# A change to a kernel

A Trainium2 kernel in Tile. Each change is traced through the code before it is run; then its result is given, and at the end why.

## The inputs

From the reference program:

~~~python
D_MODEL = 1024
BATCH = 1
SEQ = 256
DEPTH = 1
HEAD_DIM = 64
DILATED_GROUPS = ((128, 1), (512, 4), (2048, 16))
N_DIL = len(DILATED_GROUPS)
HEADS_PER_GROUP = 8
N_ATTN_HEADS = N_DIL * HEADS_PER_GROUP
ATTN_WIDTH = N_ATTN_HEADS * HEAD_DIM
ATTN_OUT_WIDTH = HEADS_PER_GROUP * HEAD_DIM
ATTN_BLOCK = 128
N_REL_BUCKETS = 32
REL_MAX_DISTANCE = 2048
D_INNER = 2 * D_MODEL
SSM_HEAD_DIM = 64
N_SSM_HEADS = D_INNER // SSM_HEAD_DIM
N_SSM_GROUPS = 4
HEADS_PER_SSM_GROUP = N_SSM_HEADS // N_SSM_GROUPS
D_STATE = 128
CONV_WIDTH = 4
SSD_CHUNK = 128
XBC_WIDTH = D_INNER + 2 * N_SSM_GROUPS * D_STATE
N_BRANCHES = 2
D_FF = -(-8 * D_MODEL // (3 * 256)) * 256
IN_PROJ_WIDTH = 3 * ATTN_WIDTH + D_INNER + XBC_WIDTH + N_SSM_HEADS + N_BRANCHES * D_MODEL
EPS = 1e-6
DEPTH_2 = 4
GRID_W = 64
CTX_LEN = 256
N_MIXERS = 3
D_FF_2 = 4 * D_MODEL
GLA_HEADS = 4
GLA_KEY_DIM = D_MODEL // 2
GLA_VAL_DIM = D_MODEL
GLA_DK = GLA_KEY_DIM // GLA_HEADS
GLA_DV = GLA_VAL_DIM // GLA_HEADS
def setup_inputs(seed=0):
    out = dict(first_inputs(seed))
    for name, value in second_inputs(seed + 1).items():
        if name != "x":
            out[name + "_2"] = value
    return out
def setup_inputs(seed=0):
    import zlib
    import numpy as np
    out = dict(_drawn_inputs(seed))
    spreads = {}
    factors = {'norm1_w': 2.782,
     'conv_b': 3.427,
     'ssm_norm_w': 4.72,
     'norm2_w': 3.795,
     'g_norm_mix_2': 5.091,
     'g_norm_mlp_2': 3.401,
     'gla_b_g_2': 4.261,
     'gla_g_head_2': 8.0,
     'conv_b_pw1_2': 43.289,
     'conv_b_dw_2': 37.326,
     'conv_ln_g_2': 43.538,
     'conv_ln_b_2': 178.795,
     'conv_b_pw2_2': 64.0,
     'attn_g_q_2': 28.379,
     'attn_g_k_2': 25.991,
     'd_skip': 2.9}
    for name, (base, spread) in spreads.items():
        noise = np.random.default_rng([zlib.crc32(name.encode()), seed]).standard_normal(out[name].shape)
        drawn = base * np.exp(spread * noise) if base else spread * noise
        out[name] = __import__('jax').numpy.asarray(drawn.astype(out[name].dtype))
    for name, factor in factors.items():
        out[name] = (out[name] * factor).astype(out[name].dtype)
    return out
~~~

## The kernel

This version passes the check below. Parts that the changes do not touch are left out, as marked.

~~~python
import math
from contextlib import ExitStack
import numpy as np
import concourse.bass as bass
import concourse.tile as tile
from concourse import mybir
from concourse._compat import with_exitstack
FT = mybir.dt.float32
FR = mybir.dt.float32r
BF = mybir.dt.bfloat16
AF = mybir.ActivationFunctionType
OP = mybir.AluOpType
AX = mybir.AxisListType
P = 128
D = 1024
KD8 = D // P
S = 256
N_HEADS = 24
N_DIL = 3
DILS = (1, 4, 16)
HPG = 8
HD = 64
WIN = 128
N_BUCKETS = 32
REL_MAX = 2048
NEG = -1.0e30
BW = 384
SSM_H = 32
SSM_G = 4
NST = 128
D_FF = 2816
NFF = D_FF // P
EPS = 1e-6
DEPTH2 = 4
DFF2 = 4 * D
GLA_H = 4
RANK = 16
CHUNK = 64
CW = 31
CPAD = CW // 2
NQ = 6
O_Q, O_K, O_V, O_Z, O_X, O_B, O_C, O_DT, O_G = (
    0, 1536, 3072, 4608, 6656, 8704, 9216, 9728, 9760)
def _ar(a, b):
    return np.arange(a, b)
def _weights():
    u = []
    def cut(name, key, idx, rows, cols, kt, cw, tm=False):
        u.append((name, key, idx, rows, cols, kt, cw, tm))
# ... lines 50 to 103 left out
def _plan():
    plan, off = {}, 0
    for name, _, _, _, _, kt, cw, _ in _weights():
        plan.setdefault(name, []).append((off, kt, cw))
        off += P * kt * cw
    return plan, off
VECS = [("one", 1), ("eps", 1), ("onesrow", 1),
# ... lines 111 to 118 left out
NVEC = _o
ROWS = [("gh0", 256), ("gh1", 256), ("gq", 64), ("gqs", 64), ("gk", 64), ("gks", 64), ("c", 2048)]
# ... lines 121 to 124 left out
NROW = _o
CSTS = [("ident", 128), ("ones", 128), ("tri", 128), ("cumf", 128), ("cumb", 128), ("maskf", 128), ("maskb", 64),
# ... lines 127 to 131 left out
NCST = _o
def _constants():
    c = np.zeros((P, NCST), np.float32)
    def put(n, a):
        o, w = COFF[n]
        c[:, o:o + w] = a
# ... lines 138 to 168 left out
def _bucket(dist):
    half = N_BUCKETS // 2
    d_f = np.maximum(dist, 1).astype(np.float32)
    large = half + (np.log(d_f / np.float32(half)) / np.float32(math.log(REL_MAX / half))
                    * np.float32(N_BUCKETS - half)).astype(np.int32)
    return np.where(dist < half, dist, np.minimum(large, N_BUCKETS - 1))
def _layout(inp):
# ... lines 176 to 201 left out
    def put(n, a, rows=P):
        o, w = VOFF[n]
        vec[:rows, o:o + w] = a
# ... lines 205 to 207 left out
    ones = np.zeros((P, 1), np.float32)
    ones[RANK] = ones[32 + RANK] = 1.0
    put("onesrow", ones)
    put("norm1", fm(inp["norm1_w"][0]))
    put("norm2", fm(inp["norm2_w"][0]))
# ... lines 213 to 245 left out
    cst, hot = _constants()
    tok = lambda a: np.ascontiguousarray(a.T.reshape(KD8, P, S).transpose(1, 0, 2))
    x = inp["x"][0]
    wm = inp["w_mod_2"].reshape(4, D, 48, P).transpose(0, 2, 3, 1)
    return {"x": tok(x), "ctx": tok(inp["ctx_2"][0]), "wpk": wpk, "wmod": np.ascontiguousarray(wm),
            "vec": np.concatenate([vec, quad.reshape(P, -1)], 1), "row": row, "cst": cst, "hot": hot, "g2": g2}
class Ps:
    def __init__(self, t):
        self.t = t
        self.begun = set()
    def start(self, lo=0, hi=128):
        want = range(lo // 32, (hi + 31) // 32)
        new = [q for q in want if q not in self.begun]
        self.begun.update(new)
        assert len(new) in (0, len(want))
        return bool(new)
DIR = 6
NU, SHIFT = 3, (2, 5)
SSD = 2, 6, 8, 8
PO3, MI3 = 'hf', 1
WARM = 16, 12, 16, 24, 16
INI = (0, 2), (0, 2), (0, 4), (0, 4), (0, 0), (0, 0), (0, 0), (0, 0)
LNB, SUMS, LNG = 1, {6: (0, 1, 2, 3, 4, 5)}, (0xaa, 0xff)
FK, FA, FPE = 'k', 1, True
CACT = (1, 1), (0, 0), (0, 0)
WRAW, WHI, MRAW = 3, 5, 3
PEN = 0, 1, 1
MR, MATT = (1, 4, 1), 0
LQ, LV, PR, TS = 2, 2, 8, (0, 1, 2, 3)
MBE = 4, 0, 2, 0
MB1, MMLP, MEV, MGLA = 2, 0, 1, (0, 0, 0, 0, 8, 0, 0)
TAPS = [(2, 0, 11, 1)] + [(2, 0, 11, 0)] * 4 + [(2, 0, 11, 1), (4, 0, 5, 1), (6, 0, 1, 1)]
NCT, NDG, NUU = 4, 1, 1
LN, TH = "natural_log_exp_and_others", "exp_and_others"
SETS = {AF.Ln: (LN,), AF.Exp: (LN, TH), AF.Tanh: (TH,)}
@with_exitstack
def tile_blocks(ctx: ExitStack, tc: tile.TileContext, x, cx, wpk, wmod, vecd, rowd, cstd, hotd, g2d, out,
                stages=("b1", "l0", "l1", "l2", "l3")):
    nc = tc.nc
    plan, _ = _plan()
    PSUM = bass.MemoryType.PSUM
    V, A, T, G = nc.vector, nc.scalar, nc.tensor, nc.gpsimd
    glob = ctx.enter_context(tc.tile_pool(name="glob", bufs=1))
    ps_p = ctx.enter_context(tc.tile_pool(name="psum", bufs=1, space=PSUM))
    dr = ctx.enter_context(tc.tile_pool(name="dr", bufs=1, space=bass.MemoryType.DRAM))
    class Pool:
        def __init__(self, name, w=512):
            self.w = w
            self.cm = tc.tile_pool(name=name, bufs=1, reuse_waits="tile")
        def __enter__(self):
            self.p = self.cm.__enter__()
            self.n = {}
            return self
        def __exit__(self, *a):
            return self.cm.__exit__(*a)
        def tags(self, **n):
            self.n.update(n)
            return self
        def __call__(self, tag, shape, dt=FT, pad=None):
            return self.p.tile(shape, dt, name=tag, tag=tag, bufs=self.n[tag], padded_shape=pad)
    def ct(pool, n=512, tag="ct"):
        return pool(tag, [P, n], pad=[P, pool.w if tag == "ct" else n])
    def PL():
        return Ps(ps_p.tile([P, 512], FT, name="pl", tag="pl", bufs=3))
    def PA():
        return Ps(ps_p.tile([P, 512], FT, name="pa", tag="pa", bufs=5))
    def S0(n):
        return glob.tile([P, n], FT, name="s0", tag="s0", bufs=16, padded_shape=[P, 16])
    cst = glob.tile([P, COFF["cos"][0]], FT, name="cst")
    vec = glob.tile([P, NVEC], FT, name="vec")
    X = glob.tile([P, KD8, 512], FT, name="X")
    MOD = glob.tile([P, DEPTH2, 48, 2], FT, name="MOD")
    cs = glob.tile([P, 2, D], FT, name="cs")
    def vv(n, i=0, w=1):
        o = VOFF[n][0] + i
        return vec[:, o:o + w]
    def cc(n):
        o, w = COFF[n]
        return cst[:, o:o + w]
    ident, ones = cc("ident"), cc("ones")
    tab = {"cur": None, "load": None, "since": []}
    def order(a, b):
        tc.add_manual_dep(a, b.name, mybir.DependencyInfo(mybir.DependencyClass.NoSync, mybir.DependencyReason.DATA),
                          reason="table set")
    def act(out, in_, f, **kw):
        if f in SETS:
            if tab["cur"] not in SETS[f]:
                ld = A.preload_act_table_set(SETS[f][0]).ins
                for i in tab["since"]:
                    order(ld, i)
                tab.update(cur=SETS[f][0], load=ld, since=[])
            i = A.activation(out, in_, f, **kw).ins
            order(i, tab["load"])
            tab["since"].append(i)
        else:
            A.activation(out, in_, f, **kw)
    zero = glob.tile([P, P], BF, name="zero")
    V.memset(zero, 0.0)
    def warm(n, after=None):
        b = PA().t.rearrange("p (r i) -> p r i", r=4)
        for i in range(n):
            m = T.matmul(b, zero, zero[:, None, :].to_broadcast([P, 4, P]), start=True, stop=True).ins
            if after is not None:
                order(m, after)
    last_unit = [None]
    class Unit:
        def __init__(self, name, i, after=()):
            off, self.kt, self.cw = plan[name][i]
            n = self.kt * self.cw
            self.parts = []
            last_unit[0] = self
            for h in range(n // 1024):
                raw = glob.tile([P, 1024], FT, name="wraw", tag="wraw", bufs=WRAW)
                self.dma = nc.sync.dma_start(raw, bass.AP(tensor=wpk.tensor, offset=wpk.offset + off + h * 1024, ap=[[n, P], [1, 1024]])).ins
                hi = glob.tile([P, 1024], FR, name="whi", tag="whi", bufs=WHI)
                lo = glob.tile([P, 1024], FR, name="wlo", tag="wlo", bufs=WHI)
                i = A.copy(hi, raw).ins, V.tensor_tensor(lo, raw, hi, op=OP.subtract).ins
                for a, b in zip(i, after[h] if after and isinstance(after[0], tuple) else after):
                    if b is not None:
                        order(a, b)
                self.parts.append((hi, lo))
        def cols(self, o, n):
            hi, lo = self.parts[o // 1024]
            return hi[:, o % 1024:o % 1024 + n], lo[:, o % 1024:o % 1024 + n]
        def at(self, k, f):
            return self.cols((f * self.kt + k) * P, P)
        def row(self, k):
            return self.cols(k * self.cw, self.cw)
    def mm3(ps, o, a, b, stop):
        for i, (l, r) in enumerate(((a[0], b[0]), (a[0], b[1]), (a[1], b[0]))):
            T.matmul(o, l, r, start=ps.start(), stop=stop and i == 2)
    def split(src, hi, lo):
        A.copy(hi, src)
        return V.tensor_tensor(lo, src, hi, op=OP.subtract).ins
    class Acts:
        def __init__(self, n, tag):
            self.n, self.per, self.t, self.tag = n, 512 // n, {}, tag
        def at(self, k, c0=0, n=None):
            i = k // self.per
            if i not in self.t:
                self.t[i] = [glob.tile([P, self.per, self.n], FR, name=self.tag, tag=self.tag, bufs=16, padded_shape=[P, 512 // self.n, self.n])
                             for _ in range(2)]
            hi, lo = self.t[i]
            n = self.n if n is None else n
            return hi[:, k % self.per, c0:c0 + n], lo[:, k % self.per, c0:c0 + n]
    def H2():
        return glob.tile([P, 2, 256], FT, name="hA", tag="hA", bufs=16)
    def O2(shape, dt=FT):
        return glob.tile(shape, dt, name="oA", tag="oA", bufs=16)
    norm_end, hold = [], []
    def rstd_of(pool, ps, n, N, tag="ct"):
        y, vh, t, r = (ct(pool, N, tag) for _ in range(4))
        act(y, ps, AF.Ln, bias=vv("eps"), scale=1.0 / n)
        V.tensor_scalar(vh, ps, -0.5 / n, -0.5 * EPS, op0=OP.mult, op1=OP.add)
        act(y, y, AF.Exp, scale=-0.5)
        sq = A.activation(t, y, AF.Square).ins
        tab["since"].append(sq)
        V.tensor_tensor(t, t, vh, op=OP.mult)
        norm_end[:] = sq, V.scalar_tensor_tensor(r, t, 1.5, y, op0=OP.add, op1=OP.mult).ins
        return r
    def rstd_small(ss, n, w):
        y, vh, t, r = S0(w), S0(w), S0(w), S0(w)
        act(y, ss, AF.Ln, bias=vv("eps"), scale=1.0 / n)
        act(y, y, AF.Exp, scale=-0.5)
        V.tensor_scalar(vh, ss, -0.5 / n, -0.5 * EPS, op0=OP.mult, op1=OP.add)
        V.tensor_tensor(t, y, y, op=OP.mult)
        V.tensor_tensor(t, t, vh, op=OP.mult)
        V.scalar_tensor_tensor(r, t, 1.5, y, op0=OP.add, op1=OP.mult)
        return r
    def sumsq(pool, get, nk, N, pe=False, tag="ct", gain=None):
        acc = None
        ps = PA()
        for k in range(nk):
            q = ct(pool, N, tag)
            act(q, get(k), AF.Square, **({"scale": vv(gain, k)} if gain else {}))
            if pe:
                T.matmul(ps.t[:, :N], ones, q, start=k == 0, stop=k == nk - 1)
            elif k == nk - 1:
                if acc is not None:
                    T.matmul(ps.t[:, :N], ones, acc, start=True, stop=False)
                T.matmul(ps.t[:, :N], ones, q, start=acc is None, stop=True)
            elif acc is None:
                acc = q
            else:
                V.tensor_tensor(acc, acc, q, op=OP.add)
        return ps.t[:, :N]
    def norm_plain(pool, get, g, N, pe=False):
        r = rstd_of(pool, sumsq(pool, get, KD8, N, pe), D, N)
        warm(WARM[2])
        h = Acts(N, "hA")
        for k in range(KD8):
            f = ct(pool, N)
            V.scalar_tensor_tensor(f, get(k), vv(g, k), r, op0=OP.mult, op1=OP.mult)
            last = split(f, *h.at(k))
        hold[:] = [last]
        return h
    mod_state = {"i": 0, "after": None, "pool": None}
    mod_layers = [l for l in range(DEPTH2) if f"l{l}" in stages]
    def mod_step():
# ... lines 445 to 447 left out
        ld = nc.sync.dma_start(raw, wmod[l, f]).ins
        if mod_state["after"] is not None and i < MR[0]:
            order(ld, mod_state["after"])
        for s in range(2):
            m = V.scalar_tensor_tensor(pool("mj", [P, D], BF), raw, 0.5, cs[:, s], op0=OP.mult, op1=OP.mult,
# ... lines 453 to 460 left out
    def mod_steps(l, n):
        while n and l in mod_layers and mod_state["i"] < 48 * mod_layers.index(l) + 48:
            mod_step()
            n -= 1
    def mod_until(l, q):
        while mod_state["i"] < 48 * mod_layers.index(l) + q // 2 * 16 + 16:
            mod_step()
    def mod_in(pool, n):
        mod_state["pool"] = pool.tags(mr=n, mj=1)
    def residual(ps, k, gate, N):
        for s in range(N // 256):
            c = slice(s * 256, s * 256 + 256)
            V.scalar_tensor_tensor(X[:, k, c], ps[:, c], gate(k, s), X[:, k, c], op0=OP.mult, op1=OP.add)
    def fm2(name, i, a, outer="f", after=()):
        w = Unit(name, i, after)
        ps = PL()
        order_ = [(k, f) for k in range(w.kt) for f in range(2)]
        if outer == "f":
            order_.sort(key=lambda x: x[1])
        for k, f in order_:
            mm3(ps, ps.t[:, f * 256:f * 256 + 256], w.at(k, f), a.at(k), k == w.kt - 1 and f == 1)
        return ps.t.rearrange("p (f t) -> p f t", f=2)
    def head_bias(pool):
        ud = dr.tile([24, P, BW], FT, name="ud")
        wide = []
        for g in range(N_DIL):
# ... lines 487 to 493 left out
            rows = dr.tile([HPG, BW], FT, name=f"rows{g}")
            nc.scalar.dma_start(rows, u)
            wide.append((ud[g * HPG:(g + 1) * HPG], rows))
        def spread(after):
            for dst, rows in wide:
                i = nc.scalar.dma_start(dst, rows[:, None, :].to_broadcast([HPG, P, BW])).ins
                order(i, after)
        return ud, spread
    def decays(pool, h):
        w = Unit("dt", 0)
        ps = PL()
        for k in range(KD8):
            mm3(ps, ps.t[:, :256], w.at(k, 0), h.at(k), k == KD8 - 1)
        xd = glob.tile([32, 256], FT, name="xd")
        act(xd, ps.t[0:32, :256], AF.Identity, bias=vec[0:32, VOFF["dt_bias"][0]:VOFF["dt_bias"][0] + 1])
        tmv = glob.tile([P, 128], FT, name="tmv")
        lad = dr.tile([32, 256], FT, name="lad")
        return (lambda p: decay_sums(p, xd, lad, tmv), lad,
                tmv[:, 0:64].rearrange("p (c h) -> p c h", c=2), tmv[:, 64:128].rearrange("p (c h) -> p c h", c=2))
# ... lines 513 to 516 left out
        V.tensor_scalar(den, e, 2.0, None, op0=OP.add)
        V.reciprocal(den, den)
        V.tensor_tensor(z, e, den, op=OP.mult)
        V.tensor_tensor(z2, z, z, op=OP.mult)
# ... lines 521 to 524 left out
        V.tensor_tensor(pol, pol, z, op=OP.mult)
        V.scalar_tensor_tensor(e, xd, 0.0, pol, op0=OP.max, op1=OP.add)
# ... lines 527 to 533 left out
        ps = PA()
# ... lines 535 to 538 left out
    def attention(pool, h, ud, spread, ab, late):
# ... lines 540 to 550 left out
        def proj(name, dst, i):
            ps = fm2(name, i, h)
            t = O2([P, 2, 256]) if name == "q" else pool(name, [P, 2, 256])
            A.copy(t, ps)
            dst.append(t)
# ... lines 556 to 563 left out
        def load_bias(hh):
            bt = bts[hh] = pool("bt", [P, 3, 256])
            row = ud[hh]
            nc.gpsimd.dma_start(bt, bass.AP(tensor=row.tensor, offset=row.offset + 128, ap=[[BW - 1, P], [HPG * P * BW, 3], [1, 256]]))
        def logits(hh, qb):
# ... lines 569 to 574 left out
            L = pool("L1", [P, 768]) if qb else pool("L0", [P, 384])
# ... lines 576 to 586 left out
        def soft(L):
            nm, dn = S0(1), S0(1)
            V.tensor_reduce(nm, L, axis=AX.X, op=OP.max, negate=True)
            act(L, L, AF.Exp, bias=nm, accum_out=dn)
            V.reciprocal(dn, dn)
            V.tensor_scalar(L, L, dn, None, op0=OP.mult)
        def values(hh, qb, L):
# ... lines 594 to 598 left out
            PT = pool("P1", [P, 768]) if qb else pool("P0", [P, 384])
# ... lines 600 to 617 left out
        for n, (hh, qb) in enumerate(its):
# ... lines 619 to 624 left out
            L = logits(hh, qb)
# ... lines 626 to 631 left out
    def ssd(pool, h, lad, dt_tm, la_tm, ys):
        pool.tags(la=SSD[0], m=SSD[1], ct=SSD[2], c1=SSD[3], raw=2)
        c1 = lambda: ct(pool, 256, "c1")
        cw = glob.tile([P, 120], FT, name="cw")
# ... lines 636 to 650 left out
        for g in range(SSM_G):
# ... lines 652 to 690 left out
            pt = PA()
            T.matmul(pt.t, btm[:, 0, :], xde, start=True, stop=True)
            st = ct(pool)
            A.copy(st, pt.t)
            yg = [pool("ct", [P, 2, 256]) for _ in range(2)]
            for i in range(2):
# ... lines 697 to 699 left out
                M = []
                for c in range(2):
# ... lines 702 to 706 left out
                    V.tensor_tensor(m, m, btm[:, 1 + c, None, :].to_broadcast([P, 4, P]), op=OP.mult)
                    M.append(m)
                py = PA()
                for f in range(2):
                    for a in range(2):
                        j = f * 2 + a
                        x_ = slice((i * 4 + j) * HD, (i * 4 + j + 1) * HD)
                        o = py.t[a * 64:a * 64 + 64, f * 256:f * 256 + 256]
                        T.matmul(o[:, 0:P], xdt[0][:, x_], M[0][:, j, :], start=py.start(a * 64, a * 64 + 64), stop=False)
                        T.matmul(o[:, P:256], xdt[1][:, x_], M[1][:, j, :], start=False, stop=False)
                        T.matmul(o[:, P:256], st[:, x_], Ce[:, j, :], start=False, stop=f == 1)
                for f in range(2):
                    V.scalar_tensor_tensor(yg[i][:, f, :], xs[i][:, f, :], vv("d_skip", g * 4 + i * 2 + f),
                                           py.t[:, f * 256:f * 256 + 256], op0=OP.mult, op1=OP.add)
                V.scalar_tensor_tensor(yg[i], yg[i], 0.5, zt[i], op0=OP.mult, op1=OP.mult)
            rs = rstd_of(pool, sumsq(pool, lambda k: yg[k // 2][:, k % 2, :], 4, 256, tag="c1"), 512, 256, "c1")
            for f in range(4):
                t = c1()
                V.scalar_tensor_tensor(t, yg[f // 2][:, f % 2, :], vv("ssm_norm", g * 4 + f), rs, op0=OP.mult, op1=OP.mult)
                split(t, *ys.at(g * 4 + f))
    def open_nt():
        nt[0] = ctx.enter_context(Pool("nt", 256)).tags(ct=8)
    def block1(early, final):
        with Pool("b1a") as pool:
            pool.tags(ct=10, hot=3, u=3)
            h = norm_plain(pool, lambda k: X[:, k, 0:256], "norm1", 256)
            ud, spread = head_bias(pool)
            late, lad, dt_tm, la_tm = decays(pool, h)
        ab = Acts(256, "oA")
        with Pool("b1b") as pool:
            attention(pool, h, ud, spread, ab, late)
        with Pool("b1c") as pool:
            mg = [X[:, 2 * i:2 * i + 2, 256:512] for i in range(4)]
            w = None
            for i in range(4):
# ... lines 742 to 749 left out
                V.scalar_tensor_tensor(mg[i], mg[i], 1.0, pb.t.rearrange("p (f t) -> p f t", f=2), op0=OP.add, op1=OP.mult)
            ys = Acts(256, "oA")
            ssd(pool, h, lad, dt_tm, la_tm, ys)
        with Pool("b1e") as pool:
            pool.tags(ct=4)
            mod_in(pool, MBE[0])
            sgs = []
            for i in range(4):
                ps = fm2("g1", i, h)
                sg = pool("ct", [P, 2, 256])
                act(sg, ps, AF.Tanh, scale=0.5)
                sgs.append(sg)
                mod_steps(0, MBE[1])
            mh = Acts(256, "hA")
            for i in range(4):
                sg = sgs[i]
# ... lines 766 to 785 left out
        with Pool("b1d", 256) as pool:
# ... lines 787 to 791 left out
            def ffo(i, a):
                w = Unit("fo", i)
                for f in range(8):
                    b = acc[f // 2]
                    for k in range(2):
                        mm3(b, b.t[:, (f % 2) * 256:(f % 2) * 256 + 256], w.at(k, f), a.at(k),
                            i == NFF // 2 - 1 and k == 1 and f % 2 == 1)
            for i in range(NFF // 2):
                a = Acts(256, "oA")
                for j in range(2):
                    ps = fm2("fi", 2 * i + j, h, "f" if i or j else FK, norm_end if FA and j and not i else ())
                    sg = ct(pool, 256)
                    act(sg, ps[:, 0, :], AF.Tanh, scale=0.5)
                    V.scalar_tensor_tensor(sg, sg, 1.0, ps[:, 0, :], op0=OP.add, op1=OP.mult)
                    V.scalar_tensor_tensor(sg, ps[:, 1, :], 0.5, sg, op0=OP.mult, op1=OP.mult)
                    split(sg, *a.at(j))
                if prev is not None:
                    ffo(i - 1, prev)
                    mod_steps(0, MB1)
# ... lines 811 to 813 left out
            for i in range(4):
                V.tensor_tensor(X[:, 2 * i:2 * i + 2, 0:256], acc[i].t.rearrange("p (f t) -> p f t", f=2),
                                X[:, 2 * i:2 * i + 2, 0:256], op=OP.add)
            s1 = sumsq(pool, lat, KD8, 256)
            s2 = sumsq(pool, lat, KD8, 256, True, gain="final")
            final(rstd_of(nt[0], s1, D, 256), s2)
    def norm_stats(pool, gm, s, pre, pe):
        c = slice(s * 256, s * 256 + 256)
        get = lambda k: X[:, k, c]
        if not pre:
            return rstd_of(pool, sumsq(pool, get, KD8, 256, pe), D, 256), lambda k: gm[:, 2 * k + s:2 * k + s + 1]
        gain, rs, s2 = pre
        t, r = ct(pool, 256), ct(pool, 256)
        act(t, rs, AF.Square)
        V.tensor_tensor(t, s2, t, op=OP.mult)
        r2 = rstd_of(pool, t, D, 256)
        V.tensor_tensor(r, r2, rs, op=OP.mult)
        gg = S0(8)
        o = VOFF[gain][0]
        V.tensor_tensor(gg, gm.rearrange("p (k s) -> p k s", s=2)[:, :, s], vec[:, o:o + 8], op=OP.mult)
        return r, lambda k: gg[:, k:k + 1]
    def norm_mod(pool, l, part, stats, s, h, pre=None):
        c = slice(s * 256, s * 256 + 256)
        r, g = stats
        for k in range(KD8):
            f = ct(pool, 256)
            hi, lo = h.at(k, s * 256, 256)
            sh = MOD[:, l, part * 24 + k, s:s + 1]
            V.scalar_tensor_tensor(f, X[:, k, c], g(k), r, op0=OP.mult, op1=OP.mult)
            act(hi, f, AF.Identity, bias=sh)
            V.scalar_tensor_tensor(lo, f, sh, hi, op0=OP.add, op1=OP.subtract)
        for k in range(KD8 if pre else 0):
            V.scalar_tensor_tensor(X[:, k, c], X[:, k, c], vv(pre[0], k), pre[1], op0=OP.mult, op1=OP.mult)
    class Norm:
        def __init__(self, l, part, N):
            self.l, self.part, self.h, self.gm = l, part, Acts(N, "hA"), None
        def stats(self, s, pool, pre=None):
            if self.gm is None:
                self.gm = S0(16)
                o = VOFF["g_mlp" if self.part else "g_mix"][0] + self.l * 8
                V.scalar_tensor_tensor(self.gm.rearrange("p (k s) -> p k s", s=2), MOD[:, self.l, self.part * 24 + 8:self.part * 24 + 16, :], 1.0,
                                       vec[:, o:o + 8, None].to_broadcast([P, 8, 2]), op0=OP.add, op1=OP.mult)
            st = norm_stats(pool, self.gm, s, pre, PEN[s if self.h.n == 512 else 2])
            if self.h.n == 256:
                warm(WARM[1])
            return lambda: norm_mod(pool, self.l, self.part, st, s, self.h, pre)
        def __call__(self, s, pool=None):
            self.stats(s, pool or nt[0])()
    nt = [None]
    def lin(name, i, h, N, bank=PL, after=()):
        w = Unit(name, i, after)
        for f in range(2):
            ps = bank()
            n = N[f] if isinstance(N, tuple) else N
            for k in range(w.kt):
                mm3(ps, ps.t[:, :n], w.at(k, f), h.at(k, 0, n), k == w.kt - 1)
            yield f, ps.t[:, :n]
    def stag(ws, h, s, outer, fs=(0, 1), bank=PL):
        ps = [bank() for _ in ws]
        order_ = [(k, i, j) for k in range(ws[0].kt) for i in range(len(ws)) for j in range(len(fs))]
        if outer == "f":
            order_.sort(key=lambda x: x[1:])
        elif outer == "h":
            order_.sort(key=lambda x: (x[0] > 5, *x[1:]))
        for k, i, j in order_:
            w, b = ws[i], ps[i]
            mm3(b, b.t[:, j * 256:j * 256 + 256], w.at(k, fs[j]), h.at(k, s * 256, 256), k == w.kt - 1 and j == len(fs) - 1)
        return [b.t for b in ps]
    def res1(ps, k, g, l, s):
        c = slice(s * 256, s * 256 + 256)
        V.scalar_tensor_tensor(X[:, k, c], ps, MOD[:, l, g + k, s:s + 1], X[:, k, c], op0=OP.mult, op1=OP.add)
    def project_out(l, name, h, N, hook, stagger=False):
        mod_until(l, 4)
        if stagger:
            ws = [Unit(name, i, stagger[2 * i:2 * i + 2]) for i in (0, 1)]
            for s in range(2):
                for i, ps in enumerate(stag(ws, h, s, "kf"[s])):
                    for f in range(2):
                        res1(ps[:, f * 256:f * 256 + 256], 2 * i + f, 16, l, s)
        for i in range(0 if stagger or N == 256 else 2):
            for f, ps in lin(name, i, h, N):
                for s in range(2):
                    res1(ps[:, s * 256:s * 256 + 256], 2 * i + f, 16, l, s)
        if N == 512:
            ws = [Unit(name, i, stagger[2 * i:2 * i + 2] if stagger else ()) for i in (2, 3)]
            for s in range(2):
                for i, ps in enumerate(stag(ws, h, s, "f")):
                    for f in range(2):
                        res1(ps[:, f * 256:f * 256 + 256], 4 + 2 * i + f, 16, l, s)
                hook(s)
        else:
            for p in range(2):
                ws = [Unit(name, 2 * p + i) for i in range(2)]
                for i, ps in enumerate(stag(ws, h, 0, PO3[p])):
                    for f in range(2):
                        res1(ps[:, f * 256:f * 256 + 256], 4 * p + 2 * i + f, 16, l, 0)
            hook(0)
    def mlp(l, N, h, hook):
        with Pool(f"mlp{l}") as pool:
            mod_in(pool, MR[1])
            mlp_in(l, N, h, hook, pool.tags(ct=8))
    def mlp_in(l, N, h, hook, pool):
        def square(ps, n):
            r, m = ct(pool, n), ct(pool, n)
            act(r, ps, AF.Relu)
            V.scalar_tensor_tensor(m, ps, 0.0, r, op0=OP.max, op1=OP.mult)
            return m
        def into(s):
            a = Acts(N, "oA")
            if s == 0 and N == 512:
                ws = [Unit(f"l{l}mi", i) for i in range(2)]
                for t in range(2):
                    for i, ps in enumerate(stag(ws, h, t, "kf"[t])):
                        m = square(ps, 512)
                        for f in range(2):
                            split(m[:, f * 256:f * 256 + 256], *a.at(2 * i + f, t * 256, 256))
                return a
            for i in range(2):
                for f, ps in lin(f"l{l}mi", 2 * s + i, h, N, after=norm_end[:] if MI3 and i and not s else ()):
                    split(square(ps, N), *a.at(2 * i + f))
            return a
        def outof(s, a):
            if s == 7 and N == 512:
                ws = [Unit(f"l{l}mo", 2 * s + c) for c in range(2)]
                for t in range(2):
                    for c in range(2):
                        for f2 in range(2):
                            ps, = stag(ws[c:c + 1], a, t, "f", (2 * f2, 2 * f2 + 1), PA)
                            for f in range(2):
                                res1(ps[:, f * 256:f * 256 + 256], c * 4 + f2 * 2 + f, 40, l, t)
                    hook(t)
                return
            for c in range(2):
                w = Unit(f"l{l}mo", 2 * s + c)
                for f in range(4):
                    ps = PA()
                    for k in range(4):
                        mm3(ps, ps.t[:, :N], w.at(k, f), a.at(k), k == 3)
                    if s >= MMLP and (c * 4 + f) % MEV == 0:
                        mod_steps(l + 1, 1)
                    for t in range(N // 256):
                        res1(ps.t[:, t * 256:t * 256 + 256], c * 4 + f, 40, l, t)
                if s == 7:
                    nc.sync.dma_start(out[:, c * 4:c * 4 + 4], X[:, c * 4:c * 4 + 4, 0:out.shape[2]])
        prev = None
        for s in range(8):
            a = into(s)
            if prev is not None:
                outof(s - 1, prev)
            prev = a
        hook(None)
        outof(7, prev)
    def gla(l, last, h, streams, hook, pending):
        with Pool(f"gla{l}") as pool:
            mod_in(pool, MR[2])
            gla_in(l, last, h, streams, hook, pending, pool.tags(q=2, k=2, v=3, sr=3, ct=8, st=5, gh=1))
    def gla_in(l, last, h, streams, hook, pending, pool):
        j = l // 3
        mods = lambda i: mod_steps(l, MGLA[i])
        NO = 256 if last else 512
        nt_ = NO // P
        gh = pool("gh", [P, 256])
        nc.sync.dma_start(gh, bass.AP(tensor=rowd.tensor, offset=rowd.offset + ROFF[f"gh{j}"][0], ap=[[0, P], [1, 256]]))
        V.tensor_scalar(gh, gh, 0.5, None, op0=OP.mult)
# ... lines 978 to 980 left out
        def qk_put(q, kk, f, ps, c):
            if f == 0:
                A.activation(q[:, c], ps, AF.Copy, scale=128.0 ** -0.5)
            else:
                A.copy(kk[:, c], ps)
        def qk(hd):
            q, kk = pool("q", [P, NO], pad=[P, 512]), pool("k", [P, 512])
            for f, ps in lin(f"l{l}qk", hd, h, (NO, 512)):
                qk_put(q, kk, f, ps, slice(0, ps.shape[1]))
            return q, kk
        def tokens(w, t2):
            ps = PL()
            for t in range(2):
                for k in range(KD8):
                    mm3(ps, ps.t[:, t * 256:t * 256 + 256], h.at(k, (t2 + t) * P, P), w.row(k), k == KD8 - 1 and t == 1)
            return ps.t
        def put_v(p):
            v = pool("v", [P, 2, 256])
            A.copy(v.rearrange("p t e -> p (t e)"), p)
            return v
        def put_r(p):
            o = pool("sr", [P, 2, 256])
            o2 = o.rearrange("p t e -> p (t e)")
            act(o2, p, AF.Tanh, scale=0.5)
            V.scalar_tensor_tensor(o2, o2, 1.0, p, op0=OP.add, op1=OP.mult)
            V.tensor_tensor(o, o, gh[:, None, :].to_broadcast([P, 2, 256]), op=OP.mult)
            return o
# ... lines 1008 to 1010 left out
        for s in streams:
            c = slice(s * 256, s * 256 + 256)
            fs = (1,) if last and s else (0, 1)
            ps, = stag([wq], h, s, "k" if s == streams[0] else "f", fs)
            for i, f in enumerate(fs):
                qk_put(*nxt, f, ps[:, i * 256:i * 256 + 256], c)
            ps = PL()
            for k in range(KD8):
                mm3(ps, ps.t[:, 0:256], wg.at(k, 0), h.at(k, s * 256, 256), k == KD8 - 1)
            act(h1[:, c], ps.t[0:64, 0:256], AF.Identity, bias=vec[0:64, VOFF["onesrow"][0]:VOFF["onesrow"][0] + 1])
# ... lines 1021 to 1024 left out
        for hd in range(GLA_H):
            for d in range(2):
# ... lines 1027 to 1031 left out
                m = gates[hd, d] = glob.tile([P, 512], FT, name="oA", tag="oA", bufs=16)
# ... lines 1033 to 1049 left out
    def gla_head(l, hd, nt_, pool, q, kk, v, sr, gates, om, next_qk, mods):
# ... lines 1051 to 1054 left out
        mid, last = [], []
# ... lines 1056 to 1109 left out
        def add(t, l_, r_):
            todo[t] -= 1
            o = 1 - t % 2
            T.matmul(at(t), l_, r_, start=pos[t // 2].start(), stop=todo[t] == 0 and todo[t - t % 2 + o] == 0)
# ... lines 1114 to 1153 left out
        return nxt
    def conformer(l, h, hook):
        with Pool(f"conv{l}") as pool:
            conformer_in(l, h, hook, pool.tags(ct=NCT, u=NU, acc=8, hw=1, dg=NDG, wq=1, half=1, U=NUU, D4=1))
    def conformer_in(l, h, hook, pool):
        N = 512
# ... lines 1160 to 1164 left out
        UW = 512 + 3 * CPAD
# ... lines 1166 to 1174 left out
        acc, last7 = [], []
        at = lambda k: acc[k]
        def glu(i, pa, pg, dst, ns):
            n = ns * 256
            sg, av = ct(pool, n), ct(pool, n)
            act(sg, pg, AF.Tanh, bias=bg[:, i:i + 1], scale=0.5)
            act(av, pa, AF.Identity, bias=vv("b_pw1", i))
            V.scalar_tensor_tensor(dst, sg.rearrange("p (s t) -> p s t", s=ns), 1.0,
                                   av.rearrange("p (s t) -> p s t", s=ns), op0=OP.add, op1=OP.mult)
# ... lines 1184 to 1187 left out
        def taps(i):
# ... lines 1189 to 1192 left out
            if nq:
                L = 256 + CPAD + 256 + 4 * (nq - 1)
                U = pool("U", [P, 4, L], pad=[P, 4, 512 + CPAD + 4 * (NQ - 1)])
# ... lines 1196 to 1231 left out
        pd, p2, part, summed = [], [], [], []
        def shift():
            pm_ = PA().t
            for k in range(SHIFT[0]):
                T.matmul(pm_, ones, at(k), start=k == 0, stop=k == SHIFT[0] - 1)
            A.activation(sh, pm_, AF.Copy, scale=-1.0 / (SHIFT[0] * P))
# ... lines 1238 to 1287 left out
        ds, rs, ends = [], [], []
        def stats(s):
            d, q = ct(nt[0], 256), ct(nt[0], 256)
            A.activation(d, pd[0][:, cs_[s]], AF.Copy, scale=1.0 / D)
            act(q, d, AF.Square)
            V.scalar_tensor_tensor(q, p2[0][:, cs_[s]], 1.0 / D, q, op0=OP.mult, op1=OP.subtract)
            rs.append(rstd_of(pool, q, 1, 256))
            ends.extend(norm_end)
            ds.append(d)
# ... lines 1297 to 1312 left out
        at_ = None, *last7, *ends
        project_out(l, f"l{l}p2", u2, N, hook, [tuple(at_[j] for j in x) for x in INI])
    def gqa(l, h, hook):
        N = 512
        with Pool(f"gqa{l}") as pool:
            pool.tags(k=4, v=2, rope=1, g4=1, cs=1)
            qf = [[O2([P, 512], FR) for _ in range(2)] for _ in range(8)]
            kf = [[pool("k", [P, 512], FR) for _ in range(2)] for _ in range(2)]
            vt = [pool("v", [P, 2, 256]) for _ in range(2)]
            with Pool(f"gqp{l}") as p2:
                gqa_project(l, h, pool, p2.tags(ct=7), qf, kf, vt)
            om = Acts(N, "oA")
            with Pool(f"gqs{l}") as p2:
                gqa_attend(p2.tags(pr=PR, PT=4), qf, kf, vt, om)
            project_out(l, f"l{l}o", om, N, hook)
    def gqa_project(l, h, pool, p2, qf, kf, vt):
        rope = pool("rope", [P, 2, 2, 128])
# ... lines 1330 to 1339 left out
        def heads(src, i, s):
            hh = lambda: p2("ct", [P, 2, 4, 64])
            f3 = lambda a: a.rearrange("p t h e -> p (t h) e")
            s3 = src.rearrange("p (h e) -> p h e", h=8)
            sq, xn = hh(), hh()
            act(f3(sq), s3, AF.Square)
            ss = S0(8)
            V.tensor_reduce(ss, f3(sq), axis=AX.X, op=OP.add)
            rs = rstd_small(ss, 64, 8)
            V.tensor_tensor(f3(xn), s3, rs[:, :, None].to_broadcast([P, 8, 64]), op=OP.mult)
            if s == 0:
                o, y = hh(), hh()
                C, R = (rope[:, i, c, :].rearrange("p (t e) -> p t e", t=2)[:, :, None, :] for c in range(2))
                V.tensor_tensor(o, xn, C.to_broadcast([P, 2, 4, 64]), op=OP.mult)
                V.tensor_tensor(y[:, :, :, 0:32], xn[:, :, :, 32:64], R[:, :, :, 0:32].to_broadcast([P, 2, 4, 32]), op=OP.mult)
                V.tensor_tensor(y[:, :, :, 32:64], xn[:, :, :, 0:32], R[:, :, :, 32:64].to_broadcast([P, 2, 4, 32]), op=OP.mult)
                V.tensor_tensor(o, o, y, op=OP.add)
                return o
            V.tensor_tensor(f3(xn), f3(xn), g4[:, i * 128:i * 128 + 64][:, None, :].to_broadcast([P, 8, 64]), op=OP.mult)
            return xn
        def part(w, c, s):
            ps = PL()
            for t in range(2):
                for k in range(KD8):
                    mm3(ps, ps.t[:, t * 256:t * 256 + 256], h.at(k, (2 * s + t) * P, P), w.row(k), k == KD8 - 1 and t == 1)
            if c == 5:
                A.copy(vt[s].rearrange("p t e -> p (t e)"), ps.t)
                return
            return heads(ps.t, c // 4, s).rearrange("p t h e -> p t (h e)")
        def turn(o, c, s):
            pt = PA()
            for f in range(2):
                for t in range(2):
                    T.transpose(pt.t[:, f * 256 + t * P:f * 256 + t * P + P], o[:, t, f * P:f * P + P], ident)
            for f in range(2):
                dst = kf[f] if c == 4 else qf[c * 2 + f]
                split(pt.t[:, f * 256:f * 256 + 256], *(d[:, s * 256:s * 256 + 256] for d in dst))
        ws = {c: Unit(f"l{l}qkv", c) for c in (4, 5)}
        todo = []
        for c, s in [(4, 0), (5, 0), (4, 1), (5, 1)] + [(c, s) for c in range(4) for s in range(2)]:
            if c not in ws:
                ws[c] = Unit(f"l{l}qkv", c)
            o = part(ws[c], c, s)
            if len(todo) == 2:
                turn(*todo.pop(0))
            if o is not None:
                todo.append((o, c, s))
        warm(WARM[4])
        for x_ in todo:
            turn(*x_)
    def gqa_attend(pool, qf, kf, vt, om):
        PTs, pos = {}, {}
        def logits(ft, t):
            nk, k0 = (512, 0) if t < 2 else (256, 256)
            ps = [PA() for _ in range(2)]
            q = [[x[a * 64:a * 64 + 64, t * P:t * P + P] for x in qf[ft]] for a in range(2)]
            k = [[x[a * 64:a * 64 + 64, k0:k0 + nk] for x in kf[ft // 4]] for a in range(2)]
            for i, (l, r) in enumerate(((0, 0), (0, 1), (1, 0))):
                for a in range(2):
                    T.matmul(ps[a].t[:, :nk], q[a][l], k[a][r], start=i == 0, stop=i == 2)
            return [b.t[:, :nk] for b in ps]
        def soft(pss):
            nm, dn = S0(2), S0(2)
            out = []
            for a, ps in enumerate(pss):
                V.tensor_reduce(nm[:, a:a + 1], ps, axis=AX.X, op=OP.max, negate=True)
                pr = pool("pr", [P, ps.shape[1]], pad=[P, 512])
                act(pr, ps, AF.Exp, bias=nm[:, a:a + 1], accum_out=dn[:, a:a + 1])
                out.append(pr)
            V.reciprocal(dn, dn)
            for a, pr in enumerate(out):
                G.tensor_scalar(pr, pr, dn[:, a:a + 1], None, op0=OP.mult)
            return out
        def values(ft, t, prs):
            nk = prs[0].shape[1]
            for a, pr in enumerate(prs):
# ... lines 1416 to 1419 left out
                PT = PTs[ft, a] if t < 2 else PTs[ft, a][1]
# ... lines 1421 to 1425 left out
        def final(ft):
            po = PA()
            for c, nb in ((0, 4), (1, 2)):
                for b in range(nb):
                    for a in range(2):
                        r0 = a * 64
                        vc = (2 * (ft // 4) + a) * 64
                        kb = b if c == 0 else 2 + b
                        T.matmul(po.t[r0:r0 + 64, c * 256:c * 256 + 256], vt[kb // 2][:, kb % 2, vc:vc + 64], PTs[ft, a][c][:, b, :],
                                 start=po.start(r0, r0 + 64), stop=c == 1 and b == nb - 1)
            split(po.t, *om.at(ft))
        its = [(ft, t) for ft in range(8) for t in TS]
        lq = [logits(*it) for it in its[:LQ]]
        prev = []
        def rest():
            it = prev.pop(0)
            values(*it)
            if it[1] == TS[-1]:
                final(it[0])
# ... lines 1445 to 1455 left out
    if "b1" in stages:
        for k in range(0, KD8, 2):
            (nc.scalar if k % 4 else nc.sync).dma_start(X[:, k:k + 2, 0:256], x[:, k:k + 2])
    else:
# ... lines 1460 to 1462 left out
    def conditions(th_):
        o = ROFF["c"][0]
        nc.scalar.dma_start(cs.rearrange("p s d -> p (s d)"), bass.AP(tensor=rowd.tensor, offset=rowd.offset + o, ap=[[0, P], [1, 2 * D]]))
        for s in range(2):
            for i in range(2):
                c, th = cs[:, s, i * 512:i * 512 + 512], th_()
                act(th, c, AF.Tanh, scale=0.5)
                V.scalar_tensor_tensor(c, th, 1.0, c, op0=OP.add, op1=OP.mult)
    layers = [l for l in range(DEPTH2) if f"l{l}" in stages]
    nxt = Norm(layers[0], 0, 512) if layers else None
    def early(pool):
        if nxt:
            mod_until(layers[0], 1)
            nxt(1, pool)
    pending = []
    def final(rs, s2):
        if nxt:
            pending.append(nxt.stats(0, nt[0], ("final", rs, s2)))
        else:
            for k in range(KD8):
                V.scalar_tensor_tensor(X[:, k, 0:256], X[:, k, 0:256], vv("final", k), rs, op0=OP.mult, op1=OP.mult)
    if "b1" in stages:
        block1(early, final)
    else:
        conditions(lambda: O2([P, 512]))
        nc.scalar.dma_start(X[:, :, 256:512], cx)
        open_nt()
    if layers:
        if "b1" not in stages:
            with Pool("mods") as pool:
                mod_in(pool, 4)
                mod_until(layers[0], 5)
            nxt(1)
            nxt(0)
    for i, l in enumerate(layers):
        last = l == DEPTH2 - 1
        mid = Norm(l, 1, 256 if last else 512)
        if l % 3 == 0:
            gla(l, last, nxt.h, (1, 0) if i == 0 else (0, 1), mid, pending)
        elif l % 3 == 1:
            conformer(l, nxt.h, mid)
        else:
            gqa(l, nxt.h, mid)
        if i + 1 < len(layers):
            after = Norm(layers[i + 1], 0, 512)
            def hook(s, l2=layers[i + 1], n=after):
                if s is None:
                    mod_until(l2, 1)
                else:
                    n(s)
        else:
            after, hook = None, lambda s: None
        mlp(l, 256 if last else 512, mid.h, hook)
        nxt = after
    if f"l{DEPTH2 - 1}" not in stages:
        nc.sync.dma_start(out, X[:, :, 0:out.shape[2]])
_ORDER = ["x", "ctx", "wpk", "wmod", "vec", "row", "cst", "hot", "g2"]
def kernel(**inputs):
    import concourse.bacc as _bacc
    import concourse.tile as _tile
    from concourse.bass_utils import run_bass_kernel_spmd as _run
    lay = _layout({k: np.asarray(v) for k, v in inputs.items()})
    nc = _bacc.Bacc("TRN2", target_bir_lowering=False, num_devices=1)
    arrays, args = {}, []
    for n in _ORDER:
        a = np.ascontiguousarray(lay[n])
        arrays[f"in_{n}_dram"] = a
        args.append(nc.dram_tensor(f"in_{n}_dram", a.shape, mybir.dt.from_np(a.dtype), kind="ExternalInput").ap())
    args.append(nc.dram_tensor("out_0_dram", (P, KD8, S), FT, kind="ExternalOutput").ap())
# ... lines 1532 to 1537 left out
~~~

## The check

Each version is built for the chip and then run in the instruction-level simulator with its race detector on. The run must end, and the outputs must be finite and agree with the reference within bounds. A version can fail by a data race, a semaphore race, a deadlock, NaN or inf, wrong values, a read of memory that it has not written, or a refusal by the build. The simulator fills memory that was never written with NaN and refuses most reads of bytes that still belong to an earlier tile. Tile gives a tile its slot at its first write; tiles of one tag take their slots in the order in which the code first writes them, while other ready work may be reordered; a deadlock over slots is found when the kernel is built. The race detector takes semaphore waits and drains, with what follows from them, as order. Queue order serves between TensorE's matmuls and transposes, except in the row-tile case below; on another engine it does not order a compute instruction's write after an earlier compute instruction's read, whatever the distance. It also counts as data races, when nothing orders them, two engines on one PSUM bank and 32-partition quadrant, reads included; two matmuls from different row tiles of one tiling mode into one bank and quadrant; and two Pool instructions in which different Q7 cores both read or both write the same 16 partitions, the cores being counted from each operand's start partition. A wait on an engine's compute instruction covers its earlier compute instructions. Most reads of SBUF or PSUM bytes last written under another tensor's name are refused, padding included.

## Change 1, to the kernel above

~~~diff
--- before.py
+++ after.py
@@ -260,6 +260,7 @@
         assert len(new) in (0, len(want))
         return bool(new)
 DIR = 6
+LATE = 8
 NU, SHIFT = 3, (2, 5)
 SSD = 2, 6, 8, 8
 PO3, MI3 = 'hf', 1
@@ -393,8 +394,10 @@
     def O2(shape, dt=FT):
         return glob.tile(shape, dt, name="oA", tag="oA", bufs=16)
     norm_end, hold = [], []
-    def rstd_of(pool, ps, n, N, tag="ct"):
-        y, vh, t, r = (ct(pool, N, tag) for _ in range(4))
+    def rstd_of(pool, ps, n, N, tag="ct", r=None):
+        y, vh, t = (ct(pool, N, tag) for _ in range(3))
+        if r is None:
+            r = ct(pool, N, tag)
         act(y, ps, AF.Ln, bias=vv("eps"), scale=1.0 / n)
         V.tensor_scalar(vh, ps, -0.5 / n, -0.5 * EPS, op0=OP.mult, op1=OP.add)
         act(y, y, AF.Exp, scale=-0.5)
@@ -429,6 +432,10 @@
             else:
                 V.tensor_tensor(acc, acc, q, op=OP.add)
         return ps.t[:, :N]
+    late = []
+    def run_late():
+        while late:
+            late.pop(0)()
     def norm_plain(pool, get, g, N, pe=False):
         r = rstd_of(pool, sumsq(pool, get, KD8, N, pe), D, N)
         warm(WARM[2])
@@ -725,7 +732,7 @@
                 V.scalar_tensor_tensor(t, yg[f // 2][:, f % 2, :], vv("ssm_norm", g * 4 + f), rs, op0=OP.mult, op1=OP.mult)
                 split(t, *ys.at(g * 4 + f))
     def open_nt():
-        nt[0] = ctx.enter_context(Pool("nt", 256)).tags(ct=8)
+        nt[0] = ctx.enter_context(Pool("nt", 256)).tags(ct=6, sq=2)
     def block1(early, final):
         with Pool("b1a") as pool:
             pool.tags(ct=10, hot=3, u=3)
@@ -846,13 +853,32 @@
             V.scalar_tensor_tensor(X[:, k, c], X[:, k, c], vv(pre[0], k), pre[1], op0=OP.mult, op1=OP.mult)
     class Norm:
         def __init__(self, l, part, N):
-            self.l, self.part, self.h, self.gm = l, part, Acts(N, "hA"), None
-        def stats(self, s, pool, pre=None):
+            self.l, self.part, self.h, self.gm, self.acc = l, part, Acts(N, "hA"), None, {}
+        def gains(self):
             if self.gm is None:
                 self.gm = S0(16)
                 o = VOFF["g_mlp" if self.part else "g_mix"][0] + self.l * 8
                 V.scalar_tensor_tensor(self.gm.rearrange("p (k s) -> p k s", s=2), MOD[:, self.l, self.part * 24 + 8:self.part * 24 + 16, :], 1.0,
                                        vec[:, o:o + 8, None].to_broadcast([P, 8, 2]), op0=OP.add, op1=OP.mult)
+        def square(self, k, s):
+            x_ = X[:, k, s * 256:s * 256 + 256]
+            if s not in self.acc:
+                self.acc[s] = ct(nt[0], 256, "sq")
+                act(self.acc[s], x_, AF.Square)
+                return
+            q = ct(nt[0], 256)
+            act(q, x_, AF.Square)
+            V.tensor_tensor(self.acc[s], self.acc[s], q, op=OP.add)
+        def put_off(self, s):
+            self.gains()
+            def rest():
+                ps = PA().t[:, :256]
+                T.matmul(ps, ones, self.acc[s], start=True, stop=True)
+                r = rstd_of(nt[0], ps, D, 256, r=self.acc[s])
+                norm_mod(nt[0], self.l, self.part, (r, lambda k: self.gm[:, 2 * k + s:2 * k + s + 1]), s, self.h)
+            late.append(rest)
+        def stats(self, s, pool, pre=None):
+            self.gains()
             st = norm_stats(pool, self.gm, s, pre, PEN[s if self.h.n == 512 else 2])
             if self.h.n == 256:
                 warm(WARM[1])
@@ -875,13 +901,17 @@
             order_.sort(key=lambda x: x[1:])
         elif outer == "h":
             order_.sort(key=lambda x: (x[0] > 5, *x[1:]))
-        for k, i, j in order_:
+        for n, (k, i, j) in enumerate(order_):
+            if n == LATE:
+                run_late()
             w, b = ws[i], ps[i]
             mm3(b, b.t[:, j * 256:j * 256 + 256], w.at(k, fs[j]), h.at(k, s * 256, 256), k == w.kt - 1 and j == len(fs) - 1)
         return [b.t for b in ps]
-    def res1(ps, k, g, l, s):
+    def res1(ps, k, g, l, s, norm=None):
         c = slice(s * 256, s * 256 + 256)
         V.scalar_tensor_tensor(X[:, k, c], ps, MOD[:, l, g + k, s:s + 1], X[:, k, c], op0=OP.mult, op1=OP.add)
+        if norm is not None:
+            norm.square(k, s)
     def project_out(l, name, h, N, hook, stagger=False):
         mod_until(l, 4)
         if stagger:
@@ -889,18 +919,18 @@
             for s in range(2):
                 for i, ps in enumerate(stag(ws, h, s, "kf"[s])):
                     for f in range(2):
-                        res1(ps[:, f * 256:f * 256 + 256], 2 * i + f, 16, l, s)
+                        res1(ps[:, f * 256:f * 256 + 256], 2 * i + f, 16, l, s, hook)
         for i in range(0 if stagger or N == 256 else 2):
             for f, ps in lin(name, i, h, N):
                 for s in range(2):
-                    res1(ps[:, s * 256:s * 256 + 256], 2 * i + f, 16, l, s)
+                    res1(ps[:, s * 256:s * 256 + 256], 2 * i + f, 16, l, s, hook)
         if N == 512:
             ws = [Unit(name, i, stagger[2 * i:2 * i + 2] if stagger else ()) for i in (2, 3)]
             for s in range(2):
                 for i, ps in enumerate(stag(ws, h, s, "f")):
                     for f in range(2):
-                        res1(ps[:, f * 256:f * 256 + 256], 4 + 2 * i + f, 16, l, s)
-                hook(s)
+                        res1(ps[:, f * 256:f * 256 + 256], 4 + 2 * i + f, 16, l, s, hook)
+                hook.put_off(s)
         else:
             for p in range(2):
                 ws = [Unit(name, 2 * p + i) for i in range(2)]
@@ -940,8 +970,8 @@
                         for f2 in range(2):
                             ps, = stag(ws[c:c + 1], a, t, "f", (2 * f2, 2 * f2 + 1), PA)
                             for f in range(2):
-                                res1(ps[:, f * 256:f * 256 + 256], c * 4 + f2 * 2 + f, 40, l, t)
-                    hook(t)
+                                res1(ps[:, f * 256:f * 256 + 256], c * 4 + f2 * 2 + f, 40, l, t, hook)
+                    hook.put_off(t)
                 return
             for c in range(2):
                 w = Unit(f"l{l}mo", 2 * s + c)
@@ -961,7 +991,8 @@
             if prev is not None:
                 outof(s - 1, prev)
             prev = a
-        hook(None)
+        if hook is not None:
+            mod_until(hook.l, 1)
         outof(7, prev)
     def gla(l, last, h, streams, hook, pending):
         with Pool(f"gla{l}") as pool:
@@ -1361,6 +1392,8 @@
             ps = PL()
             for t in range(2):
                 for k in range(KD8):
+                    if t * KD8 + k == LATE:
+                        run_late()
                     mm3(ps, ps.t[:, t * 256:t * 256 + 256], h.at(k, (2 * s + t) * P, P), w.row(k), k == KD8 - 1 and t == 1)
             if c == 5:
                 A.copy(vt[s].rearrange("p t e -> p (t e)"), ps.t)
@@ -1505,14 +1538,9 @@
             gqa(l, nxt.h, mid)
         if i + 1 < len(layers):
             after = Norm(layers[i + 1], 0, 512)
-            def hook(s, l2=layers[i + 1], n=after):
-                if s is None:
-                    mod_until(l2, 1)
-                else:
-                    n(s)
         else:
-            after, hook = None, lambda s: None
-        mlp(l, 256 if last else 512, mid.h, hook)
+            after = None
+        mlp(l, 256 if last else 512, mid.h, after)
         nxt = after
     if f"l{DEPTH2 - 1}" not in stages:
         nc.sync.dma_start(out, X[:, :, 0:out.shape[2]])
~~~

### Trace

1. The hunks in order.
- `LATE = 8` is a new constant.
- `rstd_of` takes an optional `r`, so it draws three or four `ct` tiles.
- A `late` list and `run_late()` are new.
- Pool `nt` goes from `ct=8` to `ct=6, sq=2`.
- `Norm` gains `gains`, `square` (tag `sq`, `nt` `ct`) and `put_off`, which queues a closure that uses one PA bank and writes the `hA` tiles.
- `stag` calls `run_late()` at the ninth entry of its order.
- `res1` takes `norm` and squares X after updating it.
- `project_out` (N=512) and `outof(7)` call `put_off` in place of `hook`.
- `hook(None)` becomes `mod_until(hook.l, 1)`.
- gqa's `part` runs `run_late()` when `t * KD8 + k == LATE`.
- The driver passes the Norm `after` itself.

2. `rstd_of` with `r=self.acc[s]`. In `rest`, the matmul reads `self.acc[s]` as its moving operand and writes PA. Then `scalar_tensor_tensor(r, ...)` overwrites acc. The tile tracks that read before the write, and the write also follows from Ln on the matmul's bank. Both are FT in SBUF. This closes.

3. Is `sq=2` enough? Each Norm that goes through `put_off` holds acc for s=0 and s=1. The next Norm's first `square` comes one full stage later. Between `project_out` of layer 0 and `outof(7)` lie the mlp's stags, which have longer orders, so the earlier accs can be released. That closes, provided the closures really run where intended. Step 6 tests this.

4. Is `ct=6` enough in `nt`? The heaviest printed use is conformer `stats`. At the second s, d0 and r0 are held, then d1, q1, y, vh make six. The tile t is first written by Square, after Ln and `vh` have read q1, so q1's slot can free. Then r: d0, r0, d1, y, t plus r make six, with vh freed after the mult. For `final`: rs, t, y2, vh2 are live, then t2 after t is dead, then r2, then r. At most six are live. This closes. The space change is zero if the `sq` tiles are [P,256]: eight tiles before, eight after.

5. `project_out`, N=512, second half. `ws` has two units and `stag(ws, h, s, "f")` has kt·2·2 entries. For gla and gqa the outputs are 1024 wide and kt is 8, so 32 entries.
At s=0 the list is empty at n=8. Then `put_off(0)` gives late=[rest0].
At s=1, n=8 runs rest0, which writes `mid.h` columns 0:256. Then `put_off(1)` gives late=[rest1].
The mlp begins with `stag(ws, h, 0, "k")`: two units, kt 8, 32 entries. Entries 0..7 read columns 0:256, already written. At n=8 rest1 writes columns 256:512, read only at t=1. The X columns of s=0 are complete before rest0 reads them, since all eight `res1` calls for s=0 precede it. This place is sound.

6. `outof(7)`, N=512. Question: does `n == LATE` occur here? The call is `stag(ws[c:c+1], a, t, "f", (2 * f2, 2 * f2 + 1), PA)`. The order is `range(ws[0].kt)` × `range(1)` × `range(2)`. kt of `l{l}mo`: the other branch of `outof` runs `for k in range(4)` with stop `k == 3`, and `a` is filled at `2*i+f`, which is 0..3. So kt=4 and the order has 4·1·2 = 8 entries, n = 0..7. `n == 8` never occurs.

7. Follow the calls. At t=0 there are four stags of eight entries, then `hook.put_off(0)`: late=[rest0]. At t=1 there are four stags of eight entries again, with no `run_late`, then `put_off(1)`: late=[rest0, rest1]. `mlp` returns. Nothing has written `after.h`. The old code called `n(s)` here, which wrote all hi/lo tiles of that s. The removed hook was the only writer before the next layer.

8. Does anything flush the list before the next layer reads h? `run_late` is called only in `stag` and `part`.
Layer 1 (conformer): the lines that project are left out. If they use `stag` on `nxt.h`, its entries 0..7 precede the flush.
Layer 2 (gqa) is printed: the first consumer is `part(ws[4], 4, 0)`. At t=0, k=0..7 it executes `mm3(..., h.at(k, 0, P), ...)`, and the flush comes only at t=1, k=0. Neither `Unit` nor the pool openings flush.
Layer 3 (gla) is printed partly: `stag([wq], h, s, "k", fs)` with s=0 has 16 entries. Entries 0..7 read `h.at(0..3, 0, 256)` before n=8.

9. What does the first such read see? `h.at(k)` creates the `hA` tiles of the Acts at that moment and returns them as matmul operands. For layer 2, all sixteen hi/lo tiles are read by 24 matmuls (8 k, three products each) before any `act(hi, ...)` or `scalar_tensor_tensor(lo, ...)` is traced. Dependencies follow trace order, so the later norm writes are ordered after these reads rather than before. The operands are therefore bytes never written under these tiles. The 16 `hA` slots last held `mid.h` of the previous mlp, another tile's data. A wait cannot repair this, since no write precedes the read.

10. Could the omitted conformer lines escape with a flush of their own? The diff adds none there, and layer 2 would fail anyway on printed lines: layer 1's mlp ends with the same eight-entry stags.

11. Remaining places. For the last layer, N=256 uses `hook(0)`, which calls `Norm.__call__` directly, and `after` is None, guarded by `if hook is not None`. `put_off` uses the gains after `mod_until(hook.l, 1)`, so MOD is filled. Added squares on ScalarE and adds on VectorE read X right after its update, a tracked dependency. Nothing earlier fails.

12. Weighing. The sole finding holds on every schedule: the deferred norm never fires inside `outof(7)`, since its stags have eight entries numbered 0..7 and the trigger is 8. The next layer then reads h before any write. The expected outcome is a refused read of unwritten or stale tile bytes. A refusal or a slot deadlock at build is a smaller possibility, because a tile gets its slot at its first write.

Verdict before the run: it reads memory that it has not written, or goes out of bounds (chance of passing: 4 in 100).

### Result

The version read memory that it had not written, or went out of bounds.

~~~text
RuntimeError: Attempt to read data for sbuf tensor hA_13678 (id: 2044) accessed memory that's potentially conflicting with
  - hA_10506 (line 387, id: 1506)
~~~

## Trying a fix

Steps 6 to 9 found it: `hA_13678` is read with its slot's bytes still those of `hA_10506`, no norm having written it. A trigger must fire inside eight-entry stags and before half 1 is read; `LATE = 4` gives that in `stag` and `part` alike.

~~~diff
--- before.py
+++ after.py
@@ -261,5 +261,5 @@
         return bool(new)
 DIR = 6
-LATE = 8
+LATE = 4
 NU, SHIFT = 3, (2, 5)
 SSD = 2, 6, 8, 8
~~~

In `outof(7)` the first stag of t=1 now reaches n=4 and runs rest0, so columns 0:256 are written before the next layer. Its first stag or `part` reads only that half and runs rest1 at entry 4. Bank and slot counts stay: one more PA, two `sq`, at most six `ct`. The left-out conformer lines are the risk: they likely begin with a stag on s=0, but a full-width first read would still fail. Chance of passing: 77 in 100.

The patched version passed the check.

The run confirms that `LATE = 4` closes the fault in the simulator; the patched version was not run on a chip. It cures: the norms are written before their readers, and the deferral stays. It gives up four entries of matmul work traced ahead of each flush in `part` and in the longer stags. The try said too much with "must fire inside eight-entry stags": a call of `run_late()` traced after `outof(7)` and before the next layer's first read would also put the writes ahead of the reads. "One more PA" is no change of `LATE`; `rest` already took it. `hook.put_off(t)` is still unguarded for a shortened `stages`, where `after` can be None.

## Why change 1 failed

A tile must be written before a matmul reads it, since most reads of bytes last written under another tile's name are refused; the rule comes from the check and the message. Before the change, `hook(t)` in `outof(7)` called `n(s)` at once, so all of `after.h` was written before the mlp returned. A chip would be harmed too: by the code's order, the matmuls multiply the earlier tile's activations, giving wrong values (not run).

The trace in hindsight. The forecast was right. Steps 6 and 7 decided it; steps 8 and 9 carried it to the `hA` operands.

Step 11 is false in "adds on VectorE read X": the added `V.tensor_tensor(self.acc[s], self.acc[s], q, op=OP.add)` reads acc and q; only the Square reads X. Step 4 counts y, vh, t and r of conformer `stats` in `nt`, but `rstd_of(pool, q, 1, 256)` draws them from the `pool` passed in, by the printed lines the conformer's own; only d and q are `nt` tiles there. Neither affected the finding.

Step 8 met the left-out conformer lines and rested on the printed `part` instead. Step 10 rightly showed that layer 2 fails regardless. The result settles that the build did not stop it first, the doubt left in step 12. The patched version, which differs only in `LATE`, shows that the `ct=6, sq=2` counts hold when the kernel is built.

To carry over. When work is put off to a trigger at a fixed loop index, count the entries of every loop that is relied on to fire it, the shortest included, and check that each put-off write is traced before the first read of the bytes it fills. The whole queue need not be empty by the first reader: with `LATE = 4`, rest1 runs after the next `part` has begun on columns 0:128, and before anything reads columns 256:512.
